# A change to a kernel

A Trainium2 kernel in raw Bass. Each change is traced through the code before it is run; then its result is given, and at the end why.

## The inputs

From the reference program:

~~~python
D_MODEL = 1024
BATCH = 1
SEQ = 256
DEPTH = 2
N_MOD = 6
EPS = 1e-6
SSM_EXPAND = 2
SSM_D_INNER = SSM_EXPAND * D_MODEL
SSM_HEAD_DIM = 64
SSM_HEADS = SSM_D_INNER // SSM_HEAD_DIM
SSM_GROUPS = 4
SSM_STATE = 128
SSM_CONV = 4
SSM_CHUNK = 128
SSM_CONV_DIM = SSM_D_INNER + 2 * SSM_GROUPS * SSM_STATE
ATT_HEAD_DIM = 64
ATT_KV_HEADS = D_MODEL // ATT_HEAD_DIM
ATT_PATTERNS = ((128, 1), (512, 4), (2048, 16))
ATT_GROUPS = len(ATT_PATTERNS)
ATT_Q_HEADS = ATT_GROUPS * ATT_KV_HEADS
ATT_WIDTH = ATT_KV_HEADS * ATT_HEAD_DIM
REL_BUCKETS = 32
REL_MAX_DIST = 2048
HY_SIZES = (SSM_D_INNER, SSM_CONV_DIM, SSM_HEADS, ATT_Q_HEADS * ATT_HEAD_DIM, ATT_WIDTH, ATT_WIDTH)
HY_SPLITS = tuple(int(v) for v in np.cumsum(HY_SIZES)[:-1])
HY_IN_DIM = sum(HY_SIZES)
HY_OUT_DIM = SSM_D_INNER + ATT_WIDTH
CONV_WIDTH = 31
FFN_HIDDEN = -(-8 * D_MODEL // (3 * 256)) * 256
N_EVEN = (DEPTH + 1) // 2
N_ODD = DEPTH // 2
GRID_W = 64
CTX_LEN = 256
N_MIXERS = 2
NORM_EPS = 1e-6
def setup_inputs(seed=0):
    out = dict(first_inputs(seed))
    for name, value in second_inputs(seed + 1).items():
        if name != "x":
            out[name + "_2"] = value
    return out
def setup_inputs(seed=0):
    import zlib
    import numpy as np
    out = dict(_drawn_inputs(seed))
    spreads = {}
    factors = {'hy_conv_b': 8.0,
     'hy_d_skip': 3.451,
     'hy_ssm_norm_g': 4.3,
     'rel_table': 8.0,
     'cv_b_pw1': 8.0,
     'cv_b_dw': 7.63,
     'cv_ln_g': 4.998,
     'cv_ln_b': 8.0,
     'cv_b_pw2': 8.0,
     'norm_g_2': 3.548,
     'rwkv_w1_2': 8.0,
     'rwkv_w2_2': 8.0,
     'rwkv_a0_2': 8.0,
     'rwkv_k_k_2': 3.28,
     'rwkv_k_a_2': 3.434,
     'rwkv_lnx_g_2': 7.622,
     'rwkv_lnx_b_2': 8.0,
     'mla_q_norm_g_2': 8.0,
     'mla_w_qb_2': 3.243,
     'mla_kv_norm_g_2': 8.0}
    for name, (base, spread) in spreads.items():
        noise = np.random.default_rng([zlib.crc32(name.encode()), seed]).standard_normal(out[name].shape)
        drawn = base * np.exp(spread * noise) if base else spread * noise
        out[name] = __import__('jax').numpy.asarray(drawn.astype(out[name].dtype))
    for name, factor in factors.items():
        out[name] = (out[name] * factor).astype(out[name].dtype)
    return out
~~~

## The kernel

This version passes the check below. Parts that the changes do not touch are left out, as marked.

~~~python
import math
from contextlib import ExitStack
import numpy as np
import concourse.bass as bass
from concourse import mybir
F32 = mybir.dt.float32
U8 = mybir.dt.uint8
I32 = mybir.dt.int32
ACT = mybir.ActivationFunctionType
ALU = mybir.AluOpType
AX = mybir.AxisListType.X
P = 128
D = 1024
# ... lines 14 to 22 left out
ST_Z, ST_XS, ST_B, ST_C, ST_Q, ST_K, ST_V = 0, 16, 32, 36, 40, 64, 72
# ... lines 24 to 45 left out
_CONST_SIZES = [("ident", 128), ("ones", 128), ("headones", 128), ("tri", 128), ("neg", 128), ("flip", 128)]
# ... lines 47 to 52 left out
    def __init__(self, eng, sem, done=0):
        self.eng, self.sem, self.done, self.n = eng, sem, done, 0
# ... lines 55 to 82 left out
def row(k, name, i=0, n=1):
# ... lines 84 to 89 left out
def keep_warm(k, pe, bank, n):
    for _ in range(n):
        pe.matmul(k.psum[bank][:], const(k, "ident"), k.con[:, 0:512], start=True, stop=True)
def stage_opening(nc, k, a, vec, h):
    first = FIRST["mod0"]
    with ExitStack() as ctx:
        sq = ctx.enter_context(nc.sbuf_tensor("open_sq", [P, KT, T], F32))
        rstd = ctx.enter_context(nc.sbuf_tensor("open_rstd", [P, T], F32))
        def sem(name):
            return ctx.enter_context(nc.semaphore("open_" + name))
# ... lines 100 to 104 left out
        def _(sp):
            sp.dma_start(vec, a["cvec"][:, 0:D].to_broadcast([P, D])).then_inc(landed, 16)
# ... lines 107 to 136 left out
        def _(dve):
# ... lines 138 to 153 left out
            s(nc.vector.tensor_tensor(sq[:], k.x[:], rstd[:].unsqueeze(1).to_broadcast([P, KT, T]), ALU.mult))
# ... lines 155 to 164 left out
def stage_norms(nc, k, jobs, nt, width, name):
    count = len(jobs)
    with ExitStack() as ctx:
# ... lines 168 to 174 left out
        half = nt // 2
# ... lines 176 to 203 left out
        def _(dve):
# ... lines 205 to 209 left out
            for n, (src, scale, bias, dst) in enumerate(jobs):
                dve.wait_ge(rooted, n + 1)
                s(nc.vector.reciprocal(rstd[:, n, :], rstd[:, n, :]))
                s(nc.vector.tensor_tensor(sq[:, n, :, :], src, rstd[:, n:n + 1, :].to_broadcast([P, nt, width]),
# ... lines 214 to 227 left out
def slot_products(k, pe, n, turn, rhs, outs, kts=range(KT), start=True, stop=True, width=P):
    wait_slot(k, pe, n, turn)
    for i, out in enumerate(outs):
# ... lines 231 to 236 left out
def stage_hyin(nc, k, h, y, a, dtok, vec, table):
# ... lines 238 to 240 left out
    with ExitStack() as ctx:
# ... lines 242 to 247 left out
        def sem(name):
            return ctx.enter_context(nc.semaphore(name))
# ... lines 250 to 278 left out
        def _(pe):
            rhs = [h[:, kt, :] for kt in range(KT)]
            for n in range(NFIRST):
# ... lines 282 to 285 left out
                outs = [k.psum[b + i // 2][:, (i % 2) * T:(i % 2 + 1) * T] for i in range(4)]
                slot_products(k, pe, first + n, 0, rhs, outs).then_inc(k.slot_used, 1)
# ... lines 288 to 350 left out
def stage_ssm(nc, k, a, h, y, dtok, vec, table, bias_landed):
    first = FIRST["hyin"] + NFIRST
    NT = 40
    with ExitStack() as ctx:
        def sb(name, shape):
            return ctx.enter_context(nc.sbuf_tensor("ssd_" + name, shape, F32))
        def sem(name):
            return ctx.enter_context(nc.semaphore("ssd_" + name))
# ... lines 359 to 382 left out
        ident = const(k, "ident")
        block = ctx.enter_context(nc.Block())
        RAW, ABS, EXPD, ONEP, LOG1, BACK, ZERO, AROW = range(8)
        def both(ap):
            return ap.unsqueeze(1).to_broadcast([P, 2, HEADS])
# ... lines 388 to 407 left out
        def _(pe):
# ... lines 409 to 421 left out
            def turn(g):
                bt, ct, xs, hv = group(g)
                pe.wait_ge(hd_ready, 1)
                for c in range(2):
                    if g:
                        pe.wait_ge(y_down, 2 * (g - 1) + c + 1)
                    for i in range(4):
                        pe.transpose(k.psum[c][:, i * P:(i + 1) * P], xs[:, i, c * P:(c + 1) * P], ident)
# ... lines 430 to 432 left out
                pe.transpose(k.psum[2][:, 2 * P:3 * P], bt[:, 0:P], ident).then_inc(turned, 1)
            def rows(g, b):
# ... lines 435 to 441 left out
                for i in range(4):
                    col = hv[:, DA, c, half * 4 + i:half * 4 + i + 1].to_broadcast([P, P])
# ... lines 444 to 451 left out
            def outputs(g, c):
                for i in range(4):
# ... lines 454 to 458 left out
                    for e in range(2):
                        hh = 2 * i + e
                        out = k.psum[c][e * 64:(e + 1) * 64, i * P:(i + 1) * P]
                        mm = pe.matmul(out, xdt[:, c, hh, :], seg[:, 2 * c + hh // 4, hh % 4, :], start=True,
                                       stop=(c == 0), skip_group_check=True)
                        if c == 1:
                            mm = pe.matmul(out, state[:, hh * 64:(hh + 1) * 64], cdec[:, hh // 4, hh % 4, :],
                                           start=False, stop=True, skip_group_check=True)
# ... lines 467 to 497 left out
        def _(dve):
# ... lines 499 to 533 left out
            for g in range(4):
                bt, ct, xs, hv = group(g)
                dve.wait_ge(turned, g + 1)
                for c in range(2):
                    xt = k.psum[c][:].rearrange("p (h d) -> p h d", h=8)
                    nc.vector.tensor_tensor(xdt[:, c, :, :], xt, hv[:, DT, c, :].unsqueeze(2).to_broadcast(
                        [P, 8, 64]), ALU.mult).then_inc(evac, 1)
                nc.vector.tensor_tensor(xend[:], k.psum[0][:].rearrange("p (h d) -> p h d", h=8),
                                        hv[:, DT_END, 0, :].unsqueeze(2).to_broadcast([P, 8, 64]),
# ... lines 543 to 554 left out
                for b in range(4):
# ... lines 556 to 558 left out
                    nc.vector.tensor_tensor(seg[:, b, :, :], seg[:, b, :, :], cb[:, b // 2, :].unsqueeze(
                        1).to_broadcast([P, 4, P]), ALU.mult).then_inc(weighted, 1)
                for half in range(2):
                    dve.wait_ge(rowed, g * 2 + (half + 1))
                    nc.vector.tensor_tensor(cdec[:, half, :, :], cdec[:, half, :, :], ct[:, P:2 * P].unsqueeze(
                        1).to_broadcast([P, 4, P]), ALU.mult).then_inc(cdone, 1)
# ... lines 565 to 588 left out
        def _(act):
            def store(t):
# ... lines 591 to 597 left out
                at = ST_Q + 2 * pair
                if at == ST_V:
                    act.wait_ge(cvec_kept, 1)
                dst = y[:, at:at + 2, :] if at < ST_K else y[:, at:at + 2, ::-1]
# ... lines 602 to 657 left out
def stage_attention(nc, k, a, y, table, bias_landed, gain):
    NQ, NPAIR = 3 * P, 8
    first = FIRST["hyout"]
    with ExitStack() as ctx:
        def sb(name, shape):
            return ctx.enter_context(nc.sbuf_tensor("att_" + name, shape, F32))
        def sem(name):
            return ctx.enter_context(nc.semaphore("att_" + name))
# ... lines 666 to 675 left out
        ident = const(k, "ident")
# ... lines 677 to 689 left out
        def _(pe):
# ... lines 691 to 720 left out
            def turn_v(bank):
                for c in range(4):
                    mm = pe.transpose(k.psum[bank][:, c * P:(c + 1) * P],
                                      y[:, ST_V + 2 * (bank - 4) + c // 2, (c % 2) * P:(c % 2 + 1) * P], ident)
# ... lines 725 to 736 left out
            def values(i):
                pe.wait_ge(p_down, 2 * i + 2)
                for bank, at, kb, first, last in ((4, 2, 1, True, True), (5, 0, 0, True, False),
                                                  (5, 1, 1, False, True)):
                    for e in range(2):
                        mm = pe.matmul(k.psum[bank][rows(e), NQ:512], vtok[:, i, kb, 64 * e:64 * e + 64],
                                       ptok[:, i % 2, e, at * P:(at + 1) * P], start=first, stop=last,
                                       skip_group_check=True)
# ... lines 745 to 764 left out
        def _(dve):
# ... lines 766 to 778 left out
            def norm(i):
                for e in range(2):
# ... lines 781 to 787 left out
                    nc.vector.tensor_scalar(diag[:, i % 2, e, 0, :], ident, stat[:, i, e, 4:5], None, ALU.mult)
                    nc.vector.tensor_scalar(diag[:, i % 2, e, 1, :], ident, stat[:, i, e, 5:6], None,
# ... lines 790 to 842 left out
    per = -(-len(rhs) // KT)
# ... lines 844 to 871 left out
def stage_ffn(nc, k, h, up, down, gain, which, mods, cvec, vectors, bias, ahead=RING):
# ... lines 873 to 875 left out
    with ExitStack() as lay:
        hid = lay.enter_context(nc.sbuf_tensor(f"ffn_hidden{which}", [P, FT, T], F32))
        with ExitStack() as ctx:
# ... lines 879 to 897 left out
            def _(sp):
                sp.dma_start(vec[:].rearrange("p v n -> p (v n)"), cvec.to_broadcast([P, nv * D])).then_inc(
# ... lines 900 to 914 left out
            def _(pe):
                rhs = [h[:, kt, :] for kt in range(KT)]
                def one(j, t):
                    pe.wait_ge(stored, t * RING + (j + 1))
                    b = 2 * (j % 2)
                    outs = [k.psum[b + i // 2][:, (i % 2) * T:(i % 2 + 1) * T] for i in range(4)]
                    slot_products(k, pe, up + j, t, rhs, outs).then_inc(k.slot_used, 1)
# ... lines 922 to 958 left out
def stage_conformer(nc, k, a, h):
# ... lines 960 to 963 left out
    with ExitStack() as lay:
# ... lines 965 to 968 left out
        with ExitStack() as ctx:
# ... lines 970 to 987 left out
            def _(sp):
                sp.dma_start(small_ident[:], a["small_ident"]).then_inc(idents_landed, 16)
                for half in range(2):
                    sp.dma_start(twice_ident[:, half * P:half * P + P], a["con"][:, CON["ident"]:CON["ident"] + P]).then_inc(
# ... lines 992 to 996 left out
            def _(pool):
                nc.gpsimd.memset(u[:, :, 0:PAD], 0.0).then_inc(padded, 1)
                pool.wait_ge(idents_landed, 48)
                for n, i in enumerate(ON_PE):
                    nc.gpsimd.tensor_tensor(
                        diag[:, n, :, :], small_ident[:].unsqueeze(1).to_broadcast([P, TAPS, Q]),
                        row(k, "dw", i * (TAPS + 1), TAPS).unsqueeze(2).to_broadcast([P, TAPS, Q]),
                        ALU.mult).then_inc(diag_made, 1)
            @block.tensor
            def _(pe):
                rhs = [h[:, kt, :] for kt in range(KT)]
                for j in range(NS):
                    outs = [k.psum[2 * j + i // 2][:, (i % 2) * T:(i % 2 + 1) * T] for i in range(4)]
                    slot_products(k, pe, first + j, 0, rhs, outs).then_inc(k.slot_used, 1)
# ... lines 1011 to 1013 left out
                def spread_taps(n):
# ... lines 1015 to 1018 left out
                    for c in range(TAPS):
                        turn = c % 4
                        for g in range(4):
                            to = (g + turn) % 4
                            rows, cols = slice(Q * g, Q * g + Q), slice(Q * to, Q * to + Q)
                            mm = pe.matmul(k.psum[4 * (n % 2) + turn][cols, 0:T], diag[rows, n, c, :], u[rows, i, c:c + T],
                                           start=(c < 4), stop=(c >= TAPS - 4), skip_group_check=True)
# ... lines 1026 to 1093 left out
        with ExitStack() as ctx:
# ... lines 1095 to 1115 left out
            def _(dve):
# ... lines 1117 to 1119 left out
                nc.vector.tensor_tensor(v[:], v[:], mean[:, 0:1, :].to_broadcast([P, KT, T]),
# ... lines 1121 to 1125 left out
                nc.vector.tensor_tensor(v[:], v[:], mean[:, 1:2, :].to_broadcast([P, KT, T]),
# ... lines 1127 to 1138 left out
        with ExitStack() as ctx:
# ... lines 1140 to 1145 left out
            def _(pe):
                rhs = [u[:, kt, PAD:] for kt in range(KT)]
                for j in range(2):
                    outs = [k.psum[4 * j + i][:, 0:T] for i in range(4)]
                    slot_products(k, pe, first + j, 0, rhs, outs).then_inc(k.slot_used, 1)
# ... lines 1151 to 1172 left out
def stage_rwkv_in(nc, k, a, h, lora, rkv, mixes, w2, sel, half2):
    R, K, V, G, W, A = range(6)
    HALF = KT // 2
    with ExitStack() as ctx:
        def sb(name, *shape):
            return ctx.enter_context(nc.sbuf_tensor(name, [P, *shape], F32))
        def sem(name):
            return ctx.enter_context(nc.semaphore(name))
# ... lines 1181 to 1196 left out
        def _(sp):
# ... lines 1198 to 1204 left out
            for j in (K, R, V, G):
                for half in range(2):
                    at = slice(HALF * half, HALF * half + HALF)
# ... lines 1208 to 1211 left out
                    sp.dma_start(mixes[j, :, at, :], place[j][:, at, :]).then_inc(dumped, 16)
# ... lines 1213 to 1221 left out
        def _(dve):
            s = Steps(dve, step)
            for half in range(2):
                at = slice(2 * HALF * half, 2 * HALF * half + 2 * HALF)
                if half == 0:
                    dve.wait_ge(ends, 1)
                s(nc.vector.tensor_tensor(xs[:, at, 1:T - 1], hs[:, at, 0:T - 2], hs[:, at, 2:T], ALU.add))
                nc.vector.scalar_tensor_tensor(xs[:, at, :], xs[:, at, :], 0.5, hs[:, at, :], ALU.mult,
# ... lines 1230 to 1312 left out
def scan_projections(i):
    def of(n, j):
        return scan_project(n, j) if 0 < n < KT else []
    if i < -1:
        return [(0.31, 0.54, of(i + 4, 1)), (0.54, 0.77, of(i + 4, 0)), (0.77, 1, of(i + 4, 2))]
# ... lines 1318 to 1320 left out
    return [(0.02, 0.25, of(i + 3, 0) if i >= 0 else []), (0.26, 0.5, of(i + 3, 2) if i >= 0 else []),
            (0.51, 0.74, gates), (0.75, 0.98, of(i + 4, 1))]
# ... lines 1323 to 1329 left out
                            (0, 0.3, has(i + 2, scan_grams(i + 2))),
                            (0, 0.3, has(i - 1, scan_read(i - 1))),
                            (0.3, 0.36, has(i + 2, [("bonus", i + 2, j) for j in range(2)])),
                            (0.45, 1, has(i + 2, [("inv", i + 2, s) for s in range(1, LCH)])),
                            (0.42 if i + 3 else 0, 1 if i + 3 else 0.4, has(i + 3, scan_ready(i + 3))),
                            *scan_outs(i),
                            *scan_projections(i))
    return order
def stage_rwkv_scan(nc, k, a, lora, rkv, mixes, xa, o, w2, sel, half2):
    HALF_E = -math.exp(-0.5)
    W0, A0, KK_, KA, RK_, LG, LB = 0, 2, 4, 5, 6, 7, 8
    items = scan_order()
    work = {}
    for item in items:
        kind, n = item[0], item[1]
        jobs = {"lora": [(0,), (1,)], "gram": [(0,), (1,)], "gr": [(0,), (1,)], "btok": [()],
                "atok": [()], "akv": [()], "pq": [()],
                "kk": [()], "bonus": [()] if item[2:] == (0,) else [],
                "read": [()] if item[2] > 0 else []}.get(kind, [])
        for j in jobs:
            work[item + j] = 4 + len(work) % 3
    proj = [item[1:] for item in items if item[0] == "rows"]
    PROJ = 7
    wide = [item for item in items if item[0] in ("rows", "add")]
    adds = [item for item in items if item[0] == "add"]
    first = FIRST["mlain"]
    with ExitStack() as ctx:
        flat = k.ring[:].rearrange("p r s -> p (r s)")
        used = [0]
        def in_ring(*shape):
            n = int(np.prod(shape))
            ap = flat[:, used[0]:used[0] + n]
            used[0] += n
            assert used[0] <= RING * SLOT, used
            if len(shape) == 1:
                return ap
            names = "abcdef"[:len(shape)]
            return ap.rearrange(f"p ({' '.join(names)}) -> p {' '.join(names)}", **dict(zip(names, shape)))
        def sb(name, *shape):
            return ctx.enter_context(nc.sbuf_tensor("rw_" + name, [P, *shape], F32))[:]
        def sem(name):
            return ctx.enter_context(nc.semaphore("rw_" + name))
        VQ1 = [in_ring(8, 2, 64) for d in range(2)]
        BK, kd = in_ring(NCK, 2, LCH), in_ring(2, 512)
        BG1 = [in_ring(8, 2, P) for d in range(2)]
        assert used[0] == (first % RING) * SLOT
        BG = [[in_ring(8, 2, P) for d in range(2)], BG1]
        VQ = [[in_ring(8, 2, 64) for d in range(2)], VQ1]
        KP = [in_ring(8, 2, 64) for d in range(2)]
        BG.append([b[:].rearrange("p a t -> p (a t)").rearrange("p (a b c) -> p a b c", a=8, b=2) for b in (k.x, k.ctx)])
        XA = [[xa[:, 2 * p + d, :] for d in range(2)] for p in range(2)]
        RT = [[x[:, 0:512] for x in xs] for xs in XA]
        VA = [[x[:, 512:].rearrange("p (c k s) -> p c k s", k=2, s=LCH) for x in xs] for xs in XA]
        GR = [[sb(f"gr{p}{d}", NCK, 96) for d in range(2)] for p in range(2)]
        ATb, Xb, outer = sb("at", LCH, LCH), sb("x", LCH // 2, LCH), sb("outer", 144)
        kk, lwr, av = sb("kk", 512), sb("lwr", 2, 512), sb("av", 2, 512)
        ee, er, en, sg = sb("ee", 512), sb("er", 512), sb("en", 512), sb("sg", 512)
        sq = ee
        ysb, ycs = sb("ysb", 512), sb("ycs", 512)
        ysq = ysb
        U, lam = sb("u", 2, 2, 64), sb("lam", 4, 2, NCK)
        dead = xa[:, 0:2, :].rearrange("p a n -> p (a n)")
        early = dead[:, 0:2048].rearrange("p (a n) -> p a n", a=4)
        wout = [rkv.rearrange("p a b t -> p (a b t)")[:, 1024 * i:1024 * i + 1024] for i in range(3)]
        wout += [x.rearrange("p a t -> p (a t)") for x in (lora, lwr, av)]
        wout += [dead[:, 2048:3072], ATb.rearrange("p s t -> p (s t)")]
        starts, gmask = scan_tables(k)
        cen, omka, eps = const(k, "neg"), sb("omka", KT), sb("eps", 1)
        kst, kstT, rst, rstT = sb("kst", 8), const(k, "flip"), sb("rst", 8), sb("rstT", P)
        feed = sb("feed", FEED, 512 + P)
        at_dram = nc.dram_tensor("rw_at_kept", (2, 64, LCH * LCH), F32)
        mt_dram = nc.dram_tensor("rw_mt_kept", (2, 64, LCH * LCH), F32)
        x_kept = [nc.dram_tensor(f"rw_{s}_kept", (P, KT * T), F32) for s in ("x", "ctx")]
        step, inits = sem("step"), sem("inits")
        spilled, back, o_out = sem("spilled"), sem("back"), sem("o_out")
        o_kept = nc.dram_tensor("rw_o_kept", (P, 4, 512), F32).ap()
        at_out, at_in, x_out, mt_in = (sem(n) for n in ("at_out", "at_in", "x_out", "mt_in"))
        fed = [k.by_pool[f"fed{b}"] for b in range(FEED)]
        eaten, proj_done = sem("eaten"), sem("proj_done")
        wout_landed, late_landed, out_up, add_done = k.by_pool["wout_landed"], sem("late_landed"), sem("out_up"), \
# ... lines 1410 to 1415 stand in the diff
            sem(n) for n in ("sq_done", "ss_down", "kkt_down", "sig_done", "exps_done", "btok_down", "atok_down",
                              "akv_down", "pq_down", "gr_down"))
        sg_done, ysq_done, var_down, yt_down = (sem(n) for n in ("sg_done", "ysq_done", "var_down", "yt_down"))
        kkr_done, kk_done, scan_done, el_done, gram_down, rk_done, bon_down, inv_done, u_done, ysum_done, yr_done, \
            o_done = (sem(n) for n in ("kkr_done", "kk_done", "scan_done", "el_done", "gram_down", "rk_done", "bon_down",
                                       "inv_done", "u_done", "ysum_done", "yr_done", "o_done"))
        ident, headones = const(k, "ident"), const(k, "headones")
        def bank(*job):
            return k.psum[work[job]]
        def par(n, j):
            return row(k, "rw", 9 * n + j)
        def rr(n):
            return rkv[:, n % 2, 0, :]
        def kx(n):
            return rkv[:, n % 2, 1, :]
        def vb(n):
            return rkv[:, n % 2, 2, :]
        def wait_rkv(eng, n, j):
            if n:
                eng.wait_ge(proj_done, 3 * (n - 1) + (2, 1, 3)[j])
        def chunks(ap, d):
            v = ap.rearrange("p (a c s) -> p a c s", a=2, s=LCH)
            return v[:, :, ::-1, ::-1] if d else v
        def plane(buf, kind):
            return buf[:, :, kind, :].rearrange("p (a c) s -> p a c s", a=2)
        def halves(ap):
            return ap.rearrange("p (a t) -> p a t", a=2)
        def rows64(i):
            return slice(64 * i, 64 * i + 64)
        def krows(h):
            return slice(64 * h, 64 * h + 32)
        def brows(h):
            return slice(64 * h + 32, 64 * h + 64)
        block = ctx.enter_context(nc.Block())
        @block.sync
        def _(sp):
            def load(n):
                sp.wait_ge(lora_up, 2 * n)
                sp.dma_start(w2, a["lora_out"][:, :, n * P:(n + 1) * P]).then_inc(k.w2_landed, 16)
            def blocks(t, n, d, h):
                return bass.AP(t, (n % 2) * 64 * 1024 + (2 * d + h) * 16 * 1024, [[LCH, LCH], [1024, 16], [1, LCH]])
            def own_rows(t, n, q):
                return bass.AP(t, (n % 2) * 64 * 1024 + LCH * q, [[1024, 64], [2 * LCH, LCH // 2], [1, LCH]])
            for dst, src in zip(x_kept, (k.x, k.ctx)):
                sp.dma_start(dst.ap(), src[:].rearrange("p a t -> p (a t)")).then_inc(spilled, 16)
            for n in range(KT):
                for d in range(2):
                    sp.wait_ge(gram_down, 2 * (2 * n + d) + 2)
                    for h in range(2):
                        sp.dma_start(blocks(at_dram, n, d, h), BG[n % 3][d][brows(h), :, :, 96:128].rearrange(
                            "p c e t -> p (c e) t")).then_inc(at_out, 16)
                sp.wait_ge(at_out, 64 * (n + 1))
                if n:
                    sp.wait_ge(inv_done, n)
                    sp.wait_ge(x_out, 32 * n)
                for q in range(2):
                    sp.dma_start(ATb[rows64(q)].rearrange("p s t -> p (s t)"), bass.AP(
                        at_dram, (n % 2) * 64 * 1024, [[1024, 64], [1, 1024]])).then_inc(at_in, 16)
                    sp.dma_start(Xb[rows64(q)], own_rows(at_dram, n, q)).then_inc(at_in, 16)
                if n + 1 < KT:
                    load(n + 1)
                sp.wait_ge(inv_done, n + 1)
                for q in range(2):
                    sp.dma_start(own_rows(mt_dram, n, q), Xb[rows64(q)]).then_inc(x_out, 16)
                sp.wait_ge(x_out, 32 * (n + 1))
                for d in range(2):
                    for h in range(2):
                        sp.dma_start(BG[n % 3][d][brows(h), :, :, 96:128].rearrange("p c e t -> p (c e) t"),
                                     blocks(mt_dram, n, d, h)).then_inc(mt_in, 16)
            sp.wait_ge(mt_in, 64 * KT)
            sp.wait_ge(gr_up, 4 * (KT - 1))
            sp.wait_ge(o_out, 64)
            sp.dma_start(early, o_kept).then_inc(late_landed, 16)
            for n in range(6, KT):
                sp.dma_start(wout[n], a["rwout"][n]).then_inc(late_landed, 16)
            sp.wait_ge(step_up, NSTEP * (KT - 2))
            for dst, src in zip((k.x, k.ctx), x_kept):
                sp.dma_start(dst[:].rearrange("p a t -> p (a t)"), src.ap()).then_inc(back, 16)
            sp.wait_ge(step_up, NSTEP * (KT - 1))
            sp.wait_ge(gr_up, 4 * KT)
# ... lines 1496 to 1518 left out
            pool.wait_ge(wout_landed, 96)
        @block.tensor
        def _(pe):
            freed = {}
            def take(*job):
                b = work[job]
                if b in freed:
                    pe.wait_ge(*freed[b])
                return k.psum[b]
            def free(s, count, *job):
                freed[work[job]] = (s, count)
            def kk_sums(n):
                pe.wait_ge(sq_done, n + 1)
                out = take("kk", n, 0)
                for q in range(4):
                    mm = pe.matmul(out[:, 2 * q:2 * q + 2], sq[:, q * P:(q + 1) * P], half2[:, 0:2], start=True, stop=True)
                mm.then_inc(ss_up, 1)
                free(ss_down, n + 1, "kk", n, 0)
            def spread(out, src):
                for q in range(4):
                    mm = pe.matmul(out[:, q * P:(q + 1) * P], sel[0:8, q * P:(q + 1) * P], src[0:8, :], start=True,
                                   stop=True)
                return mm
            def lora_products(n, j):
                if j == 0:
                    pe.wait_ge(k.w2_landed, 16 * (n + 1))
                outs = [take("lora", n, j, d) for d in range(2)]
                for d in range(2):
                    mm = pe.matmul(outs[d], w2[rows64(d), j, :], lora[rows64(d), j, :], start=True, stop=True)
                mm.then_inc(lora_up, 1)
                for d in range(2):
                    free(sig_done, 4 * n + 2 * j + d + 1, "lora", n, j, d)
            def grams(n, d):
                u = 2 * n + d
                pe.wait_ge(el_done, u + 1)
                outs = [take("gram", n, d, e) for e in range(2)]
                for c in range(NCK):
                    for e in range(2):
                        x = XA[n % 2][d][rows64(e), 32 * c:32 * c + 32]
                        both = bass.AP(x.tensor, x.offset, [list(x.ap[0]), [512 + 32 * c + 32, 2], [1, 32]])
                        mm = pe.matmul(outs[e][rows64(c % 2), 64 * (c // 2):64 * (c // 2) + 64],
                                       BK[rows64(e), c].rearrange("p k s -> p (k s)"), both, start=True, stop=True)
                mm.then_inc(gram_up, 1)
                for e in range(2):
                    free(gram_down, 2 * u + e + 1, "gram", n, d, e)
            def turned(out, src):
                for j in range(4):
                    mm = pe.transpose(out[:, j * P:(j + 1) * P], src(j), ident)
                return mm
            def key_values(n, d, e):
                u = 2 * n + d
                pe.wait_ge(atok_down, 2 * u + 2)
                pe.wait_ge(gram_down, 2 * u + 2)
                out = take("akv", n, d, e)
                for c in range(NCK):
                    h, c2 = c % 2, c // 2
                    mm = pe.matmul(out[brows(h), 64 * c2:64 * c2 + 64], BG[n % 3][d][krows(h), c2, e, 96:128],
                                   VQ[n % 2][d][krows(h), c2, e, :], start=True, stop=True)
                mm.then_inc(akv_up, 1)
                free(akv_down, 2 * u + e + 1, "akv", n, d, e)
            def solved(n, d, e, half):
                u = 2 * n + d
                pe.wait_ge(mt_in, 64 * (n + 1))
                pe.wait_ge(akv_down, 2 * u + e + 1)
                out = take("pq", n, d, e, half)
                at = slice(4 * half, 4 * half + 4)
                for h in range(2):
                    pe.matmul(out[krows(h), :].rearrange("p (c v) -> p c v", c=4)[:, :, 64:128],
                              ident[krows(h), krows(h)], VQ[n % 2][d][krows(h), at, e, :], start=True, stop=True)
                for j in range(4):
                    c2 = 4 * half + j
                    for h in range(2):
                        x, y = VQ[n % 2][d][brows(h), c2, e, :], KP[d][brows(h), c2, e, :]
                        both = bass.AP(x.tensor, x.offset, [list(x.ap[0]), [y.offset - x.offset, 2], [1, 64]])
                        mm = pe.matmul(out[brows(h), j * P:(j + 1) * P], BG[n % 3][d][brows(h), c2, e, 96:128], both,
                                       start=True, stop=True)
                mm.then_inc(pq_up, 1)
                free(pq_down, 4 * u + 2 * half + e + 1, "pq", n, d, e, half)
            def steps_made(n, d, half):
                u = 2 * n + d
# ... lines 1599 to 1613 stand in the diff
                        for e in range(2):
                            mm = pe.matmul(outs[h][rows64(e), 96 * j:96 * j + 96], KP[d][brows(h), c2, e, :],
                                           BG[n % 3][d][brows(h), c2, e, 0:96], start=False, stop=True,
                                           skip_group_check=True)
                mm.then_inc(gr_up, 1)
                for h in range(2):
                    free(gr_down, 4 * u + 2 * half + h + 1, "gr", n, d, half, h)
            def state_rows(c):
                return k.psum[c % 2]
            def output_bank(c):
                return k.psum[2 + c // 2 % 2]
            def output_column(c, d):
                return 256 * d + LCH * (2 * (c // 4) + c % 2)
            def inner(n, c, d):
                h, c2 = c % 2, c // 2
                for e in range(2):
                    mm = pe.matmul(state_rows(c)[rows64(e), 64 * d:64 * d + 64], BG[n % 3][d][rows64(h), c2, e, 0:64],
                                   VQ[n % 2][d][rows64(h), c2, e, :], start=(d == 0), stop=(c == 0), skip_group_check=True)
                return mm
            def carried(n, c, d):
                for e in range(2):
                    mm = pe.matmul(state_rows(c)[rows64(e), 64 * d:64 * d + 64], GR[n % 2][d][rows64(e), c, 0:64],
                                   U[rows64(e), c % 2, d, :], start=False, stop=True, skip_group_check=True)
                return mm
            def read_state(n, c, d):
                at = output_column(c, d)
                for e in range(2):
                    mm = pe.matmul(output_bank(c)[rows64(1 - e), at:at + LCH], U[rows64(e), c % 2, d, :],
                                   GR[n % 2][d][rows64(e), c, 64:96], start=(d == 0 and c in (1, 2)), stop=False,
                                   skip_group_check=True)
                return mm
            def read_inner(n, c, d):
                h, c2, at = c % 2, c // 2, output_column(c, d)
                for e in range(2):
                    mm = pe.matmul(output_bank(c)[rows64(1 - e), at:at + LCH], VQ[n % 2][d][rows64(h), c2, e, :],
                                   BG[n % 3][d][rows64(h), c2, e, 64:96], start=False, stop=True, skip_group_check=True)
                return mm
            def chain(n, c):
                if c == 0:
                    pe.wait_ge(gr_down, 8 * (n + 1))
                    if n:
                        pe.wait_ge(u_done, (NCK - 1) * n)
                        pe.wait_ge(step_up, NSTEP * n)
                    for d in range(2):
                        mm = inner(n, 0, d)
                    mm.then_inc(state_up, 1)
                    for d in range(2):
                        mm = inner(n, 1, d)
                    mm.then_inc(step_up, 1)
                    return
                pe.wait_ge(step_up, NSTEP * n + c)
                if n and c == 1:
                    pe.wait_ge(ysum_done, n)
                if c < NCK:
                    pe.wait_ge(u_done, (NCK - 1) * n + c)
                    for d in range(2):
                        if c < NCK - 1:
                            mm = carried(n, c, d)
                            if d:
                                mm.then_inc(state_up, 1)
                        mm = read_state(n, c, d)
                for d in range(2):
                    if c + 1 < NCK - 1:
                        mm = inner(n, c + 1, d)
                    if c >= 2:
                        mm = read_inner(n, c - 2, d)
                mm.then_inc(step_up, 1)
            def wide_free(item):
                at = wide.index(item)
                if at and wide[at - 1][0] == "add":
                    pe.wait_ge(add_done, 2 * adds.index(wide[at - 1]) + 2)
                elif at:
                    m, l = wide[at - 1][1:]
                    if l == 3:
                        pe.wait_ge(sg_done, m + 1)
                    else:
                        pe.wait_ge(proj_done, 3 * (m - 1) + (1, 0, 2).index(l) + 1)
            def out_product(n, m, pairs):
                if pairs == LAST_PAIR:
                    pe.wait_ge(o_done, KT)
                    if m == 0:
                        pe.wait_ge(add_done, 2 * (len(adds) - KT))
                    to = k.psum[m]
                else:
                    to = k.psum[PROJ]
# ... lines 1699 to 1705 left out
                mm = pe.matmul(to, wout[n][:, m * P:(m + 1) * P], src, start=(n == pairs[0]), stop=(n == pairs[-1]))
# ... lines 1707 to 1723 left out
            for item in items:
# ... lines 1725 to 1727 left out
                elif kind == "kk" and item[2] == 1:
                    pe.wait_ge(kkr_done, n + 1)
                    out = take(*item)
                    pe.transpose(out[0:8, 0:P], kst, ident).then_inc(kkt_up, 1)
# ... lines 1732 to 1781 left out
                elif kind == "read" and item[2] == 3:
                    pe.wait_ge(yr_done, n + 1)
                    out = take(*item)
                    pe.transpose(out[0:8, 0:P], rst, ident).then_inc(yt_up, 1)
# ... lines 1786 to 1927 left out
        def _(dve):
# ... lines 1929 to 1935 left out
            for half in range(2):
                ins = v.scalar_tensor_tensor(cen[:, rows64(half)], headones[:, rows64(1 - half)], -1.0 / 64,
                                             ident[:, rows64(1 - half)], ALU.mult, ALU.add)
# ... lines 1939 to 1960 left out
            def solve(n, i):
# ... lines 1962 to 1965 left out
                if i < LCH - 1:
                    m, w = (i + 1) // 2, LCH - 1 - i
                    t = outer[:, 0:m * w].rearrange("p (m w) -> p m w", m=m)
                    s(v.tensor_tensor(t, Xb[:, 0:m, i:i + 1].to_broadcast([P, m, w]),
                                      ATb[:, i:i + 1, i + 1:].to_broadcast([P, m, w]), ALU.mult))
                    s(v.tensor_tensor(Xb[:, 0:m, i + 1:], Xb[:, 0:m, i + 1:], t, ALU.add))
                else:
                    xf = Xb.rearrange("p i t -> p (i t)")
                    for q in range(2):
                        one = xf[rows64(q), q:q + 34 * 15 + 1:34]
                        ins = v.tensor_scalar(one, one, 1.0, None, ALU.add)
                    ins.then_inc(inv_done, 1)
            for item in items:
# ... lines 1979 to 1994 left out
                elif kind == "gram":
# ... lines 1996 to 2001 left out
                    for e in range(2):
                        v.tensor_tensor(BG[n % 3][d][:, :, e, 64:128], bank(*item, e).rearrange(
                            "p (c v) -> p c v", c=8), gmask.unsqueeze(1).to_broadcast([P, 8, 64]), ALU.mult).then_inc(
# ... lines 2005 to 2017 left out
                elif kind == "chain" and item[2] < NCK - 1:
# ... lines 2019 to 2021 left out
                    v.tensor_tensor(U[:, (c + 1) % 2, :, :], k.psum[c % 2][:, 0:P].rearrange("p (d v) -> p d v", d=2),
                                    lam[:, n % 4, :, c + 1:c + 2].to_broadcast([P, 2, 64]), ALU.mult).then_inc(u_done, 1)
                elif kind == "add":
                    m, pairs = item[2:]
                    at = adds.index(item)
                    dve.wait_ge(out_up, at + 1)
                    dve.wait_ge(back, 32)
                    if pairs != FIRST_PAIRS:
                        last = [x for x in adds[:at] if x[2] == m][-1]
# ... lines 2031 to 2035 left out
                elif kind == "read" and item[2] == 0:
# ... lines 2037 to 2040 left out
                    for half in range(2):
                        at = slice(2 * half, 2 * half + 2)
                        dst = halves(ysb)[:, half, :].rearrange("p (a b t) -> p a b t", a=2, b=2)
                        fwd = y[:, :, 0, at, :].rearrange("p b a t -> p a b t")
                        bwd = y[:, :, 1, at, :].rearrange("p b a t -> p a b t")[:, ::-1, ::-1, ::-1]
# ... lines 2046 to 2060 left out
def stage_turnover(nc, k, h):
    half = KT // 2
    with ExitStack() as ctx:
        sq = ctx.enter_context(nc.sbuf_tensor("turn_sq", [P, 2, KT, T], F32))
        rstd = ctx.enter_context(nc.sbuf_tensor("turn_rstd", [P, 3, T], F32))
        def sem(name):
            return ctx.enter_context(nc.semaphore("turn_" + name))
# ... lines 2068 to 2074 left out
        def _(act):
            for n, src in enumerate((k.x, k.ctx)):
                for at in halves:
                    nc.scalar.activation(sq[:, n, at, :], src[:, at, :], ACT.Square).then_inc(squared, 1)
# ... lines 2079 to 2081 left out
            for n, at in enumerate(halves):
                act.wait_ge(x_done, n + 1)
                act.wait_ge(summed, 1)
                nc.scalar.activation(sq[:, 0, at, :], k.x[:, at, :], ACT.Square).then_inc(squared, 1)
# ... lines 2086 to 2106 left out
        def _(dve):
# ... lines 2108 to 2115 left out
            def scaled(n, which, src, ready):
                v.tensor_tensor(sq[:, n, :, :], src[:], rstd[:, which:which + 1, :].to_broadcast([P, KT, T]),
# ... lines 2118 to 2143 left out
def second_block(nc, k, a):
    mixes = nc.dram_tensor("rwkv_mixes", (4, P, KT, 512), F32).ap()
    with ExitStack() as lay:
        lora = lay.enter_context(nc.sbuf_tensor("lora", [P, 2, 512], F32))
# ... lines 2148 to 2159 left out
def stage_mla_in(nc, k, a, h, rope, qc, kvc, kpe, gate):
    first = FIRST["mlain"]
    X = slice(T, 2 * T)
    with ExitStack() as ctx:
        def sb(name, *shape):
            return ctx.enter_context(nc.sbuf_tensor("mlain_" + name, [P, *shape], F32))[:]
        def sem(name):
            return ctx.enter_context(nc.semaphore("mlain_" + name))
# ... lines 2168 to 2225 left out
        def _(dve):
# ... lines 2227 to 2235 left out
            for n, (c, parts, gains) in enumerate(((qc, 3, row(k, "qg", 0, 3)), (kvc, 2, row(k, "kvg", 0, 2)))):
                dve.wait_ge(rooted, n + 1)
                s(nc.vector.reciprocal(rstd[n], rstd[n]))
                s(nc.vector.tensor_tensor(squares[n], c[:], rstd[n].unsqueeze(1).to_broadcast([P, parts, rstd[n].shape[1]]),
# ... lines 2240 to 2243 left out
def stage_mla_up(nc, k, rope, qc, kvc, kpe, keys, v, queries, qp):
    first = FIRST["mlab"]
    with ExitStack() as ctx:
# ... lines 2247 to 2259 left out
        def _(pe):
# ... lines 2261 to 2276 left out
            for sl, (lo, tiles, banks) in enumerate((((0, D), 8, range(0, 4)), ((0, 512), 8, range(4, 8)))):
                wait_slot(k, pe, first + 1 + sl)
                w = k.ring[:, (first + 1 + sl) % RING, :]
                for m in range(tiles):
# ... lines 2281 to 2283 left out
                    for kt in range(3):
                        if sl == 0:
                            at = kt * D + m * P
                        else:
                            at = (m // 4) * 1536 + kt * 512 + (m % 4) * P
                        mm = pe.matmul(b[bk][:, (m % 2) * T:(m % 2 + 1) * T], w[:, at:at + P], qc[:, kt, :],
# ... lines 2290 to 2295 left out
        def _(pool):
            s = Steps(pool, pool_step)
            for e, rows in ((0, slice(64, P)), (1, slice(0, 64))):
                s(nc.gpsimd.tensor_copy(keys[rows, e, :, :], kpe[rows, :].unsqueeze(1).to_broadcast([64, KT, 512])))
# ... lines 2300 to 2316 left out
        def _(dve):
# ... lines 2318 to 2325 left out
            cos, sin = (rope[:, i:i + 1, :].to_broadcast([P, 2, T]) for i in range(2))
# ... lines 2327 to 2336 left out
def stage_mla_attention(nc, k, keys, v, queries, gate):
    PAIRS, TURN_LAG, VALUE_LAG = 16, 2, 3
    with ExitStack() as ctx:
        def sb(name, shape):
            return ctx.enter_context(nc.sbuf_tensor("mla_" + name, shape, F32))
        def sem(name):
            return ctx.enter_context(nc.semaphore("mla_" + name))
# ... lines 2344 to 2348 left out
        ident = const(k, "ident")
# ... lines 2350 to 2355 left out
        def _(pe):
# ... lines 2357 to 2363 left out
            def turn(w):
                for e in range(2):
# ... lines 2366 to 2369 left out
                    for c in range(4):
                        mm = pe.transpose(k.psum[4 + e][:, c * P:(c + 1) * P], prob[:, n % 8, c * P:(c + 1) * P],
                                          ident)
                    mm.then_inc(turned, 1)
            def values(w):
# ... lines 2375 to 2378 left out
                for c in range(4):
                    for e in range(2):
                        n = 2 * w + e
                        mm = pe.matmul(k.psum[6 + w % 2][head_rows(e), 0:P],
                                       v[:, c, i * P + e * 64:i * P + e * 64 + 64],
                                       ptok[:, n % 4, c * P:(c + 1) * P], start=(c == 0), stop=(c == 3),
                                       skip_group_check=True)
# ... lines 2386 to 2469 left out
        k.banks = top.enter_context(nc.psum_tensor("bank", [P, 8 * 512], F32))
# ... lines 2471 to 2533 left out
    both = np.stack([a.reshape(D, n, width), b.reshape(D, n, width)], 2)
# ... lines 2535 to 2648 left out
~~~

## The check

Each version is built for the chip and then run in the instruction-level simulator with its race detector on. The run must end, and the outputs must be finite and agree with the reference within bounds. A version can fail by a data race, a semaphore race, a deadlock, NaN or inf, wrong values, a read of memory that it has not written, or a refusal by the build. The simulator fills memory that was never written with NaN and refuses most reads of bytes that still belong to an earlier tile.

## Change 1, to the kernel above

~~~diff
--- before.py
+++ after.py
@@ -1410,6 +1410,7 @@
             sem("add_done")
         ss_up, kkt_up, kkb_up, lora_up, gram_up, btok_up, atok_up, akv_up, pq_up, gr_up = (
             sem(n + "_up") for n in ("ss", "kkt", "kkb", "lora", "gram", "btok", "atok", "akv", "pq", "gr"))
+        unit_up = sem("unit_up")
         state_up, step_up, bon_up, yc_up, var_up, yt_up, yb_up = (
             sem(n + "_up") for n in ("state", "step", "bon", "yc", "var", "yt", "yb"))
         sq_done, ss_down, kkt_down, sig_done, exps_done, btok_down, atok_down, akv_down, pq_down, gr_down = (
@@ -1599,15 +1600,24 @@
                 pe.wait_ge(pq_down, 4 * u + 2 * half + 2)
                 pe.wait_ge(btok_down, 2 * u + 2)
                 outs = [take("gr", n, d, half, h) for h in range(2)]
+                def of(h, e):
+                    return outs[h][rows64(e), 0:384].rearrange("p (c v) -> p c v", c=4)
+                for h in (1, 0):
+                    for e in range(2):
+                        at = rows64(e if h == 0 else 1 - e)
+                        unit = ident[at, at]
+                        mm = pe.matmul(of(h, e)[:, :, 0:64], unit, unit.unsqueeze(1).to_broadcast([64, 4, 64]),
+                                       start=True, stop=False, skip_group_check=True)
+                        if h:
+                            mm.then_inc(unit_up, 1)
                 for h in range(2):
+                    if h:
+                        pe.wait_ge(unit_up, 4 * u + 2 * half + 2)
                     for e in range(2):
-                        unit = ident[rows64(e), rows64(e)]
-                        to = outs[h][rows64(e), 0:384].rearrange("p (c v) -> p c v", c=4)
                         rt = RT[n % 2][d][rows64(e), 256 * half:256 * half + 256].rearrange("p (c h t) -> p c h t", h=2,
                                                                                            t=LCH)
-                        pe.matmul(to[:, :, 0:64], unit, unit.unsqueeze(1).to_broadcast([64, 4, 64]), start=True, stop=False,
-                                  skip_group_check=True)
-                        pe.matmul(to[:, :, 64:96], unit, rt[:, :, h, :], start=False, stop=False, skip_group_check=True)
+                        pe.matmul(of(h, e)[:, :, 64:96], ident[rows64(e), rows64(e)], rt[:, :, h, :], start=False,
+                                  stop=False, skip_group_check=True)
                 for j in range(4):
                     for h in range(2):
                         c2 = 4 * half + j
~~~

### Trace

1. The diff by hunk.
 - Hunk 1 adds `unit_up = sem("unit_up")`, one semaphore of the scan stage.
 - Hunk 2, in `steps_made`, adds a helper `of(h, e)`, a view of `outs[h]` on rows 64e to 64e+63, columns 0 to 383, as 4 groups of 96.
 - It moves the four identity matmuls ahead of the `rt` ones, in the order h=1 then h=0. For h=1 the operands come from `rows64(1 - e)`, and each increments `unit_up`.
 - It adds `pe.wait_ge(unit_up, 4 * u + 2 * half + 2)` before the h=1 `rt` matmuls.
 - It rewrites the `rt` matmuls through `of` and removes the names `to` and `unit` from the old loop.

2. Semaphore object. `sem` in this stage prefixes "rw_". No other printed name is `unit_up`. The stage's printed list holds about 57 semaphores made by `sem`, so this is the 58th. The Trainium skill gives 256 per core; the total in `k` is on unseen lines, and growth is one. No line printed suggests a shortage.

3. Semaphore count. One call of `steps_made(n, d, half)` has two h=1 identity matmuls, hence two increments.
 - First call, n=0, d=0, half=0: u=0, wait for 2; increments so far 2.
 - Second, half=1: wait for 4; so far 4.
 - n=3, d=1, half=0: u=7, wait for 30; calls before it 14, so 28 plus 2 is 30.
 - Last, n=7, d=1, half=1: u=15, wait for 64; 32 calls give 64.
 This assumes calls run in order of u and half. `scan_order` is largely left out, but `free(gr_down, 4 * u + 2 * half + h + 1, ...)` and `pq_down, 4 * u + 2 * half + 2` already encode that same order, and `gr_up` reaching `4 * KT` = 32 agrees with 32 calls.

4. Can the wait hang, or be met by the wrong increments? Both increments sit on PE matmuls that precede the wait in PE program order, and neither depends on anything after it. The next call's increments come after this wait in the same stream, so the value 4u+2half+2 can only be reached by this call's pair. The increment is attached to the matmul itself, which is a completion signal. The wait resolves on its own.

5. Legality of the crossed identity matmuls. For h=1, e=0: `at` = rows 64 to 127, `unit` = `ident[64:128, 64:128]`, the moving operand is `unit` broadcast to [64, 4, 64], and the output is partitions 0 to 63. Both inputs start at 64, the output at 0, giving array position (64, 0) with K=64, M=64, N=256. For e=1 the position is (0, 64). `read_state` already uses such a crossed form, `output_bank(c)[rows64(1 - e), ...]` from `U[rows64(e), ...]`. Offsets fall on 0 and 64. Legal.

6. Values. The diagonal block at 64 of an identity is an identity, so the product written is I in each of four groups, columns 96j to 96j+63, as before. `ident` comes from the constants; the stage reuses "neg" and "flip" as scratch, but the printed lines do not write "ident". Value unchanged.

7. Do the accumulation bits survive the reorder? Each identity matmul has `start=True` and clears its bank on its own two quadrants.
 - Bank B (`outs[1]`): e=0 clears quadrants 0-1, e=1 clears 2-3.
 - Bank A (`outs[0]`): likewise.
 Every `rt` matmul, `start=False`, comes after the clear of its own bank and quadrants. It writes columns 64 to 95 of each group with the bit clear, so it overwrites. The KP matmuls over 96 columns then find all bits set and add. No start falls after any `rt`. Sums are as before.

8. Entry to the banks. `outs = [take("gr", n, d, half, h) ...]` runs before the first moved matmul, so any `freed` wait for both banks is passed before U(h=1) writes. The jobs `(0,)` and `(1,)` get consecutive values of `4 + len(work) % 3`, so A and B differ. Writing B before A needs nothing further.

9. Row tiles meeting in a bank. The Trainium skill states that two TensorE writes from different row tiles of one tiling mode into one bank and quadrant collide. The new order is:
 - U1: rows 64-127 to B quadrants 0-1
 - U2: rows 0-63 to B quadrants 2-3
 - U3: rows 0-63 to A 0-1
 - U4: rows 64-127 to A 2-3
 - R1: rows 0-63 to A 0-1
 - R2: rows 64-127 to A 2-3
 - wait
 - R3: rows 0-63 to B 0-1
 - R4: rows 64-127 to B 2-3
 U1 and U2 share B but in different quadrants, which the skill measured as clean. U1 and U3 share quadrants but not a bank; U2 and U4 likewise. U3-R1 and U4-R2 have the same row tile.

10. Can R3 (rows 0-63, B 0-1) run beside U1 (rows 64-127, B 0-1)? This is the new pair on one bank and quadrant. The wait for 4u+2half+2 demands completion of both U1 and U2, so R3 after U1 and R4 after U2 are ordered. A threshold one lower would have left U2 against R4 to queue order; the arithmetic of step 3 shows it is not lower.

11. The KP matmuls that follow. `KP[d][brows(h), ...]` uses rows 32-63 for h=0 and 96-127 for h=1, writing both halves of `outs[h]`. For h=0, e=1 they write A 2-3 after R2 from rows 64-127. The KP matmul has K=32 where R2 has K=64, so the two are not of one tiling mode and the rule of step 9 does not cover them. For h=1, e=0 they write B 0-1 after R3 from rows 0-63, again with K=32 against K=64. The R order (h=0 e=0, e=1, h=1 e=0, e=1) is kept.

12. Names and waits. `to` and `unit` are not read in the printed lines after the loop, which use `outs`, `c2`, `KP`, `BG`. The last `mm` still carries `gr_up`. The `pq_down` and `btok_down` waits stay ahead of everything. No SBUF is added.

13. Forecast. The riskiest new access is the crossed identity write into B followed by `rt` from the other row tile in the same quadrants; `pe.wait_ge(unit_up, 4 * u + 2 * half + 2)` closes it with an exact count. Flags, values and bank entry hold. The remaining doubt is the unseen call order, which existing counts support. The version is expected to pass.

Verdict before the run: it passes the check (chance of passing: 88 in 100).

### Result

The version passed the check. It also gave the right result on a Trainium2 chip.

## Why change 1 passed

A near version failed with a data race:

~~~text
PsumBankConflict: PSUM bank conflict (core 0): PE WRITE(bank) and the earlier PE WRITE(bank) both use PSUM bank 5, partitions 0-31, and nothing orders them: the earlier instruction is PE instruction #3553 and engine PE is only synchronized with PE instructions through #3548. PSUM collision: two Tensor Engine matmuls from different row tiles (stationary operands at SBUF partitions 64 and 0, tiling mode 64x64) write the same PSUM bank quadrant (partitions 0-63 and 0-63) without ordering. The PE array runs different row tiles of one tiling mode concurrently; on trn2 this is NRT error 1004 (PSUM_COLLISION) at 4 or more fp32 columns per matmul and silently wrong sums at 1-2 columns.
[cut]
~~~

From that version to this one:

~~~diff
--- before.py
+++ after.py
@@ -1411,4 +1411,5 @@
         ss_up, kkt_up, kkb_up, lora_up, gram_up, btok_up, atok_up, akv_up, pq_up, gr_up = (
             sem(n + "_up") for n in ("ss", "kkt", "kkb", "lora", "gram", "btok", "atok", "akv", "pq", "gr"))
+        unit_up = sem("unit_up")
         state_up, step_up, bon_up, yc_up, var_up, yt_up, yb_up = (
             sem(n + "_up") for n in ("state", "step", "bon", "yc", "var", "yt", "yb"))
@@ -1606,7 +1607,11 @@
                         at = rows64(e if h == 0 else 1 - e)
                         unit = ident[at, at]
-                        pe.matmul(of(h, e)[:, :, 0:64], unit, unit.unsqueeze(1).to_broadcast([64, 4, 64]), start=True,
-                                  stop=False, skip_group_check=True)
+                        mm = pe.matmul(of(h, e)[:, :, 0:64], unit, unit.unsqueeze(1).to_broadcast([64, 4, 64]),
+                                       start=True, stop=False, skip_group_check=True)
+                        if h:
+                            mm.then_inc(unit_up, 1)
                 for h in range(2):
+                    if h:
+                        pe.wait_ge(unit_up, 4 * u + 2 * half + 2)
                     for e in range(2):
                         rt = RT[n % 2][d][rows64(e), 256 * half:256 * half + 256].rearrange("p (c h t) -> p c h t", h=2,
~~~

The weak place is the second bank, `outs[1]`. Its identity matmuls now take operands from `rows64(1 - e)`, while the later `rt` matmuls into the same partitions use `ident[rows64(e), rows64(e)]`. For e=0 the stationary operand starts at partition 64, then at 0, both writing output rows 0-63 of one bank; e=1 is the mirror image.

The PSUM page says different row tiles must not access one bank at the same time and software must order them; the message adds that the array runs row tiles of one tiling mode concurrently. Queue order is therefore not enough.

`pe.wait_ge(unit_up, 4 * u + 2 * half + 2)` supplies the order. Each call's two h=1 identity matmuls carry `mm.then_inc(unit_up, 1)`, so the wait needs both completed: 2 in the first call, 64 in the last.

The near version lacked the semaphore, its increments and its wait. Its message reports two PE writes to bank 5, stationary partitions 64 and 0, tiling mode 64x64, both on partitions 0-63, with nothing ordering them. It numbers only the earlier write, #3553, but within one call of `steps_made` only the h=1, e=0 identity matmul and the h=1, e=0 `rt` matmul fit those partitions on one bank.

The original kernel used the same `unit` rows for both matmuls of each e.

The trace in hindsight. One claim in step 9 is false: the PSUM page's clean runs on different quadrants of one bank paired different engines, not two TensorE writes from different row tiles such as U1 and U2. The kernel before the change already had such a pair in each bank, for e=0 and e=1, and passed. Steps 9 and 10 decided it: they picked out the identity and `rt` matmuls meeting in `outs[1]` from opposite row tiles, and tied them to the wait. Recounted, step 3 holds: 2, 4, 30 and 64 for the calls it lists, 32 calls in all; step 2's 57 earlier semaphores is also right.

Step 3 leaned on the left-out order of calls, supported by the `pq_down` and `gr_down` counts. Step 11 took the `KP` matmuls to be outside the row-tile rule because their tiling mode differs. The passing result settles both for this checker, along with the semaphore space left open in step 2. The chip run separately gave the right result. A threshold one lower, mentioned in step 10, is not run.

To carry over. When a change makes two matmuls of one tiling mode write one PSUM bank and quadrant from different stationary row tiles, look for an explicit drain or a wait that implies the earlier matmuls' completion, and recount the wait's threshold for the first, a middle and the last call.
